# A change to a kernel

A Trainium2 kernel in raw Bass. Each change is traced through the code before it is run; then its result is given, and at the end why.

## The inputs

From the reference program:

~~~python
D_MODEL = 1024
BATCH = 1
SEQ = 256
DEPTH = 1
MEM_LEN = 256
HEAD_DIM = 64
MIX_WIDTH = D_MODEL
DA_WIDTH = MIX_WIDTH // 2
SB_WIDTH = MIX_WIDTH - DA_WIDTH
DA_HEADS = DA_WIDTH // (2 * HEAD_DIM)
DA_V = 2 * HEAD_DIM
SB_HEADS = SB_WIDTH // HEAD_DIM
DA_Q_COLS = DA_HEADS * 2 * HEAD_DIM
DA_K_COLS = DA_HEADS * 2 * HEAD_DIM
DA_V_COLS = DA_HEADS * DA_V
SB_COLS = SB_HEADS * HEAD_DIM
IN_COLS = DA_Q_COLS + DA_K_COLS + DA_V_COLS + 3 * SB_COLS
ROT_DIM = HEAD_DIM // 4
ROPE_THETA = 500000.0
X_HEADS = 4
X_HEAD_DIM = D_MODEL // X_HEADS
D_FF = 4 * D_MODEL
Q_BLOCK = 128
EPS = 1e-6
ROPE_THETA_2 = 10000.0
NORM_EPS = 1e-6
NEG = -1e30
NSA_HEADS = 12
NSA_KV_GROUPS = 3
NSA_HPG = NSA_HEADS // NSA_KV_GROUPS
CMP_BLOCK = 32
CMP_STRIDE = 16
CMP_HIDDEN = 256
SLC_BLOCK = 64
SLC_TOPK = 16
WIN_SIZE = 512
SLC_Q_BLOCK = 64
WIN_Q_BLOCK = 128
DIL_PAIRS = ((128, 1), (512, 4), (2048, 16))
DIL_GROUPS = len(DIL_PAIRS)
DIL_HPG = 4
DIL_HEADS = DIL_GROUPS * DIL_HPG
def setup_inputs(seed=0):
    out = dict(first_inputs(seed))
    for name, value in second_inputs(seed + 1).items():
        if name != "x":
            out[name + "_2"] = value
    return out
def setup_inputs(seed=0):
    import zlib
    import numpy as np
    out = dict(_drawn_inputs(seed))
    spreads = {}
    factors = {'lambda_k1': 3.127,
     'lambda_q2': 3.306,
     'g_subln': 4.834,
     'g_cross': 8.0,
     'g_mem': 8.0,
     'g_mlp': 3.211,
     'norm1_g_2': 7.557,
     'q_norm_a_2': 8.0,
     'k_norm_cmp_2': 8.0,
     'k_norm_slc_2': 8.0,
     'k_norm_win_2': 8.0,
     'cmp_k_pos_2': 5.913,
     'q_norm_b_2': 8.0,
     'k_norm_b_2': 8.0,
     'norm2_g_2': 8.825,
     'cmp_v_pos_2': 6.064}
    for name, (base, spread) in spreads.items():
        noise = np.random.default_rng([zlib.crc32(name.encode()), seed]).standard_normal(out[name].shape)
        drawn = base * np.exp(spread * noise) if base else spread * noise
        out[name] = __import__('jax').numpy.asarray(drawn.astype(out[name].dtype))
    for name, factor in factors.items():
        out[name] = (out[name] * factor).astype(out[name].dtype)
    return out
~~~

## The kernel

This version passes the check below. Parts that the changes do not touch are left out, as marked.

~~~python
import math
from contextlib import ExitStack
import numpy as np
import concourse.bass as bass
from concourse import mybir
D = 1024
S = 256
P = 128
NT = S // P
KT = D // P
HD = 64
EPS = 1e-6
# ... lines 13 to 20 left out
C_ID, C_TRI, C_ONE = 0, 128, 256
# ... lines 22 to 28 left out
def constants():
# ... lines 30 to 49 left out
    for g, (win, dil) in enumerate(DIL):
# ... lines 51 to 56 left out
def build(nc, a, out):
# ... lines 58 to 60 left out
    with ctx:
# ... lines 62 to 67 left out
        LO = [sb(f"w_lo{i}", [P, 4096], f32r) for i in range(2)]
        XH = [sb(f"x_hi{i}", [P, 2048], f32r) for i in range(2)]
        XL = [sb(f"x_lo{i}", [P, 2048], f32r) for i in range(2)]
        xn = sb("xn", [P, NT, D])
        h = sb("h", [P, NT, D])
        gbuf = [sb(f"gain{i}", [P, D]) for i in range(2)]
        cst = sb("cst", [P, C_SMALL])
        mbf = sb("mbf", [P, P + C_ALL - C_SMALL], bf16)
        AR = sb("arena", [P, 16712])
        ST = sb("small", [P, 1710])
        posi = sb("posi", [P, NT], i32)
        PS = ctx.enter_context(nc.psum_tensor("ps", [P, 4096], f32))
        st_at = [0]
        def small(n):
            st_at[0] += n
            assert st_at[0] <= 1710, st_at[0]
            return ST[:, st_at[0] - n:st_at[0]]
        def bank(b, n=1):
            return PS[:, 512 * b:512 * (b + n)]
        ident = cst[:, C_ID:C_ID + P]
        tri = cst[:, C_TRI:C_TRI + P]
        negones = cst[:, C_ONE:C_ONE + P]
        identb = mbf[:, 0:P]
        def maskb(col, n):
            return mbf[:, P + col - C_SMALL:P + col - C_SMALL + n]
        u_qa, u_ka, u_va, u_vs = (AR[:, 1024 * i:1024 * i + 1024].rearrange("p (t c) -> p t c", t=NT)
                                  for i in range(4))
        qaT, kaT, qsT, ksT = (AR[:, 4096 + 1024 * i:5120 + 1024 * i] for i in range(4))
        kmT = AR[:, 8192:10240]
        vm = AR[:, 10240:12288].rearrange("p (t c) -> p t c", t=NT)
        memx = vm
        pr1 = [AR[:, 12288 + 512 * i:12800 + 512 * i] for i in range(4)]
        sbz = [AR[:, 0:768], AR[:, 14336:15104]]
        sba = [AR[:, 768:1536], AR[:, 15104:15872]]
        comb1 = AR[:, 15872:16384]
        sq1 = AR[:, 12288:13312]
        qxT = AR[:, 0:2048]
        u2 = AR[:, 0:2 * GM].rearrange("p (t c) -> p t c", t=NT)
        qT = AR[:, 8520:10056]
        kT = AR[:, 10056:11592]
        qbT = AR[:, 11592:13128]
        kbT = AR[:, 13128:14664]
        kdup = [AR[:, 11592:12360], AR[:, 12360:13128]]
# ... lines 111 to 116 stand in the diff
        ta = AR[:, 14664:16200]
        act_q = AR[:, 14664:15688]
        comb2 = gbuf[1][:, 0:256]
        g45 = AR[:, 8520:9544]
        sq_junk = AR[:, 14664:15688]
        sqb = xn[:, :, :].rearrange("p t c -> p (t c)")[:, 0:1536]
        eps = small(1)
        marks = small(40)
        ss_n, y0_n, nr_n = small(14), small(14), small(14)
        t_nr1, t_nr2 = small(48), small(48)
        rstd_n = small(14)
        r45 = small(2)
        rB, diag = AR[:, 15688:15944], AR[:, 15944:16200]
        den, nmx = small(160), small(160)
        coef = small(4)
        lamv = AR[:, 14848:15104]
        lamp = AR[:, 15104:15232]
        lams = small(2)
        lame = small(2)
        nlam = small(1)
        gsub = small(128)
        ss_s, y0_s, rs_s = small(8), small(8), small(8)
        posf = small(2)
        ang = small(32)
        rn = small(32)
        scs = small(32)
        rp = AR[:, 14336:14848]
        gq = small(6 * 64)
        T1, T2 = gbuf[1][:, 256:384], gbuf[1][:, 384:512]
        ss_h, y0_h, rs_h = small(24), small(24), small(24)
        pe2 = small(32)
        vecs = small(128)
        w2sb = sb("w2sb", [P, 2, 2, 64])
        sgn = small(72)
        smax = small(24)
        cden = small(24)
        dl = [small(24) for _ in range(4)]
        d8 = [small(8) for _ in range(3)]
        cwork = gbuf[0][:, :]
# ... lines 156 to 163 stand in the diff
        x_loaded, mem_loaded, cst_loaded = sem("x_loaded"), sem("mem_loaded"), sem("cst_loaded")
        msk_loaded, misc_loaded = sem("msk_loaded"), sem("misc_loaded")
        gain_loaded = [sem(f"gain_loaded{i}") for i in range(7)]
        out_stored = sem("out_stored")
        hi_done = sem("hi_done")
        lo_done = sem("lo_done")
        lo_first = sem("lo_first")
        w1_loaded = sem("w1_loaded")
        raw_used = sem("raw_used")
        strip_done = sem("strip_done")
        evac_done = sem("evac_done")
        tb_done = sem("tb_done")
        tb_hi = sem("tb_hi")
        tb_evac = sem("tb_evac")
        xn_ready = sem("xn_ready")
        norm_sq = sem("norm_sq")
        norm_used = sem("norm_used")
        src_ready = sem("src_ready")
        masks_ready = sem("masks_ready")
        rope_arg = sem("rope_arg")
        rope_sin = sem("rope_sin")
        lam_arg, lam_exp = sem("lam_arg"), sem("lam_exp")
        qk_ready = sem("qk_ready")
        sc_done = sem("sc_done")
        mx_done = sem("mx_done")
        ex_done = sem("ex_done")
        tr_done = sem("tr_done")
        pt_done = sem("pt_done")
        pv_done = sem("pv_done")
        post_done = sem("post_done")
        sub_sq, sub_y0 = sem("sub_sq"), sem("sub_y0")
        z_done, z_ln = sem("z_done"), sem("z_ln")
        z_sp, z_cum, z_at, z_pv = sem("z_sp"), sem("z_cum"), sem("z_at"), sem("z_pv")
        up_evac = sem("up_evac")
        sq_ready = sem("sq_ready")
        a_hi, a_lo = sem("a_hi"), sem("a_lo")
        hn_sq, hn_ss, hn_y0, hn_done = sem("hn_sq"), sem("hn_ss"), sem("hn_y0"), sem("hn_done")
        at_ready, ge_arg, ge_exp, hid_ready = (sem("at_ready"), sem("ge_arg"), sem("ge_exp"),
                                               sem("hid_ready"))
        kc_ss, kc_y0, kc_ready = sem("kc_ss"), sem("kc_y0"), sem("kc_ready")
        sg_arg, sg_exp = sem("sg_arg"), sem("sg_exp")
        cs_arg, cs_exp, pc_ready = sem("cs_arg"), sem("cs_exp"), sem("pc_ready")
# ... lines 206 to 239 left out
        for c, mode in enumerate(("tok", "tok", "tok", "T", "T", "tok")):
            col_strip(a["w_in"], 512 * c, 512, mode, 0)
        for c in range(4):
            col_strip(a["w_xkv"], 512 * c, 512, "T" if c < 2 else "tok", 1)
        for c in range(2):
            row_strip([(a["w_out"], 512 * c), (a["w_out"], 512 * c + 256)], 0, 4 * c, c == 0, c == 1)
        for c in range(2):
            col_strip(a["w_xq"], 512 * c, 512, "T", 1)
# ... lines 248 to 251 left out
        IN2 = len(strips)
# ... lines 253 to 270 left out
        W1_PARTS = [(kT.rearrange("p (k n) -> p k n", n=256), "cmp_k_w1_2", 8, 6),
# ... lines 272 to 274 left out
                    (AR[:, 16200:16712].rearrange("p (k n) -> p k n", n=256), "cmp_v_w1_2", 12, 2),
                    (xn[:, 1, 512:1024].rearrange("p (k n) -> p k n", n=256), "cmp_v_w1_2", 14, 2)]
        half_of = {}
        for n, (_, _, s) in enumerate(halves):
# ... lines 279 to 282 left out
        for s, d in enumerate(strips):
            if d["mode"] in ("tok", "T"):
                d["pair"] = 2 * (turn % 2) if not 6 <= s <= 9 else 2 * (s == 7)
                turn += 1
                banks = [d["pair"], d["pair"] + 1]
# ... lines 288 to 292 left out
            if d["mode"] in ("tok", "T") or d["last"]:
# ... lines 294 to 297 left out
        BANKED = [s for s, d in enumerate(strips) if d.get("last")]
        GAIN_OF = {11: 2, 15: 3, IN2 + 16: 6}
        def yb_bank(b):
            return 4 + (TB_Y2 + 4 + b) % 4
# ... lines 302 to 307 left out
        for t, hs in [(0, (0, 1)), (0, (2, 3)), (1, (0,)), (1, (1,)), (1, (2,)), (1, (3,))]:
            w = P * (t + 1)
            segs = []
            for hh in hs:
                for c in range(2):
                    r = slice(64 * c, 64 * c + 64)
                    segs.append(dict(
                        row=64 * c, qk=[(qaT[r, 256 * hh + P * t:256 * hh + P * t + P], kaT[r, 256 * hh:256 * hh + w])],
                        mask=[(w - P, maskb(C_CAUS, P))],
                        v=[u_va[:, k, P * hh:P * hh + P] for k in range(t + 1)], vw=P))
            units.append(dict(kind="diff", t=t, hs=hs, w=w, segs=segs, pr=pr1))
        U_X = len(units)
        for t in range(NT):
            for pair in range(2):
                segs = []
                for hh in (2 * pair, 2 * pair + 1):
                    segs.append(dict(
                        row=0, qk=[(qxT[:, 256 * k + P * t:256 * k + P * t + P], kmT[:, 256 * k:256 * k + 256])
                            for k in (2 * hh, 2 * hh + 1)],
                        mask=[], v=[vm[:, k, 256 * hh:256 * hh + 256] for k in range(NT)], vw=256))
                units.append(dict(kind="cross", t=t, hs=(2 * pair, 2 * pair + 1), w=256, segs=segs, pr=pr1))
        U_A = len(units)
        for t in range(NT):
            w = P * (t + 1)
            n = 4 if t == 0 else 2
            for u in range(12 // n):
                hs = tuple(range(n * u, n * u + n))
                segs = []
                for hh in hs:
                    r = slice(64 * (hh % 2), 64 * (hh % 2) + 64)
                    g = hh // 4
                    segs.append(dict(
                        row=r.start, qk=[(qbT[r, 256 * (hh // 2) + P * t:256 * (hh // 2) + P * t + P],
                             kbT[r, 256 * (hh // 2):256 * (hh // 2) + w])],
                        mask=[(0, maskb(C_DIL + 384 * g + P * t, w))],
                        v=[u2[:, k, VB + 64 * hh:VB + 64 * hh + 64] for k in range(t + 1)], vw=64))
                units.append(dict(kind="dil", t=t, hs=hs, w=w, segs=segs, pr=pr2))
        U_N = len(units)
        for t in range(NT):
            w = P * (t + 1)
            for u in range(6 if t == 0 else 12):
                hs = (2 * u, 2 * u + 1) if t == 0 else (u,)
                segs = []
                for hh in hs:
                    r = slice(64 * (hh % 2), 64 * (hh % 2) + 64)
                    g = hh // 4
                    for b, vcol in ((0, VS), (1, VW)):
                        kc = 768 * b + 256 * g
                        segs.append(dict(
                            row=r.start, qk=[(qT[r, 256 * (hh // 2) + P * t:256 * (hh // 2) + P * t + P], kT[r, kc:kc + w])],
# ... lines 358 to 360 left out
        NU = len(units)
# ... lines 362 to 379 left out
        def _(sp):
# ... lines 381 to 384 left out
            for n, name in enumerate(("lambda_q1", "lambda_q2", "lambda_k1", "lambda_k2")):
                misc.append((lamv[:, 64 * n:64 * n + 64], a[name][0].partition_broadcast(P)))
            misc.append((gsub, a["g_subln"][0].partition_broadcast(P)))
            for n, name in enumerate(("q_norm_a_2", "k_norm_slc_2", "k_norm_win_2", "q_norm_b_2",
                                      "k_norm_b_2", "k_norm_cmp_2")):
                misc.append((gq[:, 64 * n:64 * n + 64], a[name][0].partition_broadcast(P)))
            for n, name in enumerate(("cmp_k_pos_2", "cmp_v_pos_2")):
                misc.append((vecs[16 * n:16 * n + 16, :], a[name][0].rearrange("(t q) d -> t (q d)", q=2)))
            for n, name in enumerate(("cmp_k_w2_2", "cmp_v_w2_2")):
# ... lines 394 to 396 left out
            for n, (src, size, s) in enumerate(halves):
                if n in W1_AT:
                    sp.wait_ge(norm_used, 4)
                    sp.wait_ge(tb_done, 32)
                    for dst, kv, k0, nk in W1_PARTS[2 * W1_AT.index(n):2 * W1_AT.index(n) + 2]:
                        src1 = a[kv][0].rearrange("(k p) n -> p k n", p=P)[:, k0:k0 + nk, :]
# ... lines 403 to 409 left out
                if n >= 3:
# ... lines 411 to 416 left out
                    elif n - 3 == RAW_W1:
                        sp.wait_ge(raw_used, 1)
# ... lines 419 to 425 left out
                if n == 4:
                    sp.dma_start(AR[:, 0:C_ALL - C_SMALL], a["cst"][:, C_SMALL:C_ALL]).then_inc(msk_loaded, 16)
# ... lines 428 to 430 left out
            for b in range(4):
                t, c = b // 2, slice(512 * (b % 2), 512 * (b % 2) + 512)
# ... lines 433 to 436 left out
        def _(pool):
            for s in range(NS):
# ... lines 439 to 451 left out
                for q, n in enumerate(half_of[s]):
# ... lines 453 to 455 left out
                    for i, (c0, c1) in enumerate(parts):
# ... lines 457 to 463 left out
        def _(act):
            chain = [0]
            def link(ins):
                chain[0] += 1
                ins.then_inc(act_step, 1)
                act.wait_ge(act_step, chain[0])
            def norm_stats(i, src):
                if i == 1:
                    act.wait_ge(norm_used, i)
                junk = AR[:, 4096:5120] if i == 0 else sq_junk
# ... lines 474 to 476 left out
                c = slice(2 * i, 2 * i + 2)
# ... lines 478 to 480 left out
            def hi(s, part=None):
# ... lines 482 to 485 left out
                for q, n in enumerate(half_of[s]):
# ... lines 487 to 492 left out
            tb = [0]
            fill = [0]
            def fill_hi():
                buf, done = FILLS[fill[0]]
                act.wait_ge(strip_done, done)
                for b in range(4):
                    t, kh = b // 2, b % 2
                    act.wait_ge(tb_done, tb[0] + 1)
                    dst = XH[buf][:, 1024 * kh:1024 * kh + 1024].rearrange("p (k u) -> p k u", u=S)
                    src = bank(4 + tb[0] % 4).rearrange("p (k u) -> p k u", u=P)
                    nc.scalar.activation(dst[:, :, P * t:P * t + P], src, ACT.Copy).then_inc(tb_hi, 1)
                    tb[0] += 1
                fill[0] += 1
            def exps(n):
# ... lines 507 to 512 left out
                for i in range(last + 1):
                    c = slice(u["w"] * i, u["w"] * i + u["w"])
# ... lines 515 to 528 left out
            act.wait_ge(tb_done, 4)
# ... lines 530 to 537 left out
            tb[0] += 4
# ... lines 539 to 545 left out
            for half in range(2):
                if half == 0:
                    hi(9, 0)
                js = (2 * half, 2 * half + 1)
# ... lines 550 to 558 left out
                if half == 0:
# ... lines 560 to 563 left out
                for j in (2 * half, 2 * half + 1):
# ... lines 565 to 568 left out
                hi(10 + half)
# ... lines 570 to 585 left out
            def mlp(base, a0, abuf, before):
                for i in range(2, 16):
                    hi(base + i)
                    for j in range(8):
                        if up_strip(0, j) == i - 2:
                            act.wait_ge(sq_ready, a0 + j + 1)
                            act.wait_ge(strip_done, down_strip(base, j - 2) + 1 if j >= 2 else before)
                            c = slice(1024 * (j % 2), 1024 * (j % 2) + 1024)
# ... lines 594 to 639 left out
            for n in range(U_A, NU):
# ... lines 641 to 651 left out
            tb[0] = TB_Y2
# ... lines 653 to 667 left out
        def _(dve):
# ... lines 669 to 672 left out
            def link(ins):
                chain[0] += 1
                ins.then_inc(dve_step, 1)
                dve.wait_ge(dve_step, chain[0])
# ... lines 677 to 692 left out
            tb = [0]
            fill = [0]
# ... lines 695 to 706 left out
            def fill_lo():
                buf, done = FILLS[fill[0]]
                dve.wait_ge(strip_done, done)
                for b in range(4):
                    t, kh = b // 2, b % 2
                    dve.wait_ge(tb_hi, 4 * fill[0] + b + 1)
                    c = slice(1024 * kh, 1024 * kh + 1024)
                    dst = XL[buf][:, c].rearrange("p (k u) -> p k u", u=S)[:, :, P * t:P * t + P]
                    sub = XH[buf][:, c].bitcast(f32).rearrange("p (k u) -> p k u", u=S)[:, :, P * t:P * t + P]
                    src = bank(4 + tb[0] % 4).rearrange("p (k u) -> p k u", u=P)
                    V.tensor_tensor(dst, src, sub, ALU.subtract).then_inc(tb_evac, 1)
                    tb[0] += 1
                fill[0] += 1
            def tb_take(fn, last=None):
                dve.wait_ge(tb_done, tb[0] + 1)
                fn(bank(4 + tb[0] % 4)).then_inc(tb_evac, 1)
                tb[0] += 1
                dve.wait_ge(tb_evac, tb[0])
            def evac(s, dst, scale=None, rows=None, rb=False):
                d = strips[s]
                dve.wait_ge(strip_done, s + 1)
                src = bank(d["pair"], 2)
# ... lines 729 to 746 left out
            def residual(s, gain):
                r = BANKED.index(s)
                for b in range(4):
                    t, c = b // 2, slice(512 * (b % 2), 512 * (b % 2) + 512)
# ... lines 751 to 765 left out
            def broadcast_rstd(i, dst):
                for t in range(NT):
                    x = V.tensor_scalar(diag[:, P * t:P * t + P], ident, rstd_n[:, 2 * i + t:2 * i + t + 1], None,
# ... lines 769 to 778 left out
            for b in range(4):
                t, c = b // 2, slice(512 * (b % 2), 512 * (b % 2) + 512)
# ... lines 781 to 788 left out
            V.tensor_copy(mbf[:, P:], AR[:, 0:C_ALL - C_SMALL]).then_inc(masks_ready, 1)
            V.tensor_copy(identb, ident).then_inc(masks_ready, 1)
# ... lines 791 to 835 left out
            for x, dst, scale in ((0, qaT, 0.125), (1, kaT, 1.0)):
                for b in range(2):
                    tb_take(lambda src: V.tensor_scalar(dst[:, 512 * b:512 * b + 512], src, scale, None, ALU.mult))
# ... lines 839 to 875 left out
            dve.wait_ge(tb_done, 8)
# ... lines 877 to 891 left out
            for half in range(2):
                for j in (2 * half, 2 * half + 1):
# ... lines 894 to 896 left out
                if half == 0:
                    sub_norm()
                evac(8 + half, vm[:, :, 512 * half:512 * half + 512])
# ... lines 900 to 925 left out
            def activate(j, done, a0, abuf, i=None):
# ... lines 927 to 937 left out
                c = slice(1024 * (j % 2), 1024 * (j % 2) + 1024)
# ... lines 939 to 986 left out
                link(V.tensor_tensor(va, va, vb, ALU.add))
                dve.wait_ge(hn_y0, i + 1)
                newton(rs_h[:, 0:2 * heads], ss_h[:, 0:2 * heads], y0_h[:, 0:2 * heads], HD)
                r = bc(rs_h[:, 0:2 * heads].rearrange("p (t m) -> p t m", t=NT).unsqueeze(3), [P, NT, heads, HD])
                for o in outs:
                    link(V.tensor_tensor(o, va, r, ALU.mult))
                signal(hn_done, 1)
            def u2_evac(c):
                evac(IN2 + c, u2[:, :, 512 * c:512 * c + strips[IN2 + c]["w"]], rows=r45)
            def dup_views(buf):
                v = buf.rearrange("p (t g d c) -> p t g d c", t=NT, g=3, d=2)
                return [v[:, :, :, 0, :], v[:, :, :, 1, :]]
            u2_evac(0)
            u2_evac(1)
            x = u2[:, :, QA:QA + 768].rearrange("p t (m c) -> p t m c", c=HD)
            head_norm(0, QA, 12, 0, [x])
            u2_evac(2)
            for kv, col in ((0, KC), (1, VC)):
                for o in dup_views(cdup[:, 768 * kv:768 * kv + 768]):
                    link(V.tensor_copy(o, u2[:, :, col:col + 192].rearrange("p t (g c) -> p t g c", g=3)))
            signal(at_ready, 1)
            u2_evac(3)
            gv = sgn.rearrange("p (t c) -> p t c", t=NT)
            V.tensor_scalar(gv, u2[:, :, GA:GA + 36], -80.0, None, ALU.max).then_inc(sg_arg, 1)
            tb_take(lambda src: V.tensor_copy(pe2, src[:, 0:32]))
            for b in range(3):
                dve.wait_ge(tb_done, tb[0] + 1)
                src = bank(4 + tb[0] % 4)
                link(V.tensor_copy(kc2[0:64, 512 * b:512 * b + 512], src[0:64, :]))
                V.tensor_copy(kc2[64:128, 512 * b:512 * b + 512].rearrange("p (g u) -> p g u", u=S)[:, :, 0:S - 1],
                              src[64:128, :].rearrange("p (g u) -> p g u", u=S)[:, :, 1:S]).then_inc(tb_evac, 1)
                tb[0] += 1
                dve.wait_ge(tb_evac, tb[0])
            for kv in range(2):
                at = AT[:, 720 * kv:720 * kv + 720].rearrange("p (y g c) -> p y g c", y=16, g=3)
                src = kc2[:, 768 * kv:768 * kv + 768].rearrange("p (g c y z) -> p y g c z", g=3, y=8, z=2)
                for th in range(2):
                    pe = pe2[:, 16 * kv + 8 * th:16 * kv + 8 * th + 8]
                    link(V.tensor_tensor(at[:, 8 * th:8 * th + 8], src[:, :, :, th:th + CMP_N, 0],
                                         bc(pe.unsqueeze(2).unsqueeze(2), [P, 8, 3, CMP_N]), ALU.add))
            signal(at_ready, 1)
            for b in range(3):
                tb_take(lambda src: V.tensor_scalar(qT[:, 512 * b:512 * b + 512], src, 0.125, None, ALU.mult))
# ... lines 1030 to 1035 stand in the diff
            link(V.tensor_tensor(hg, hg, hx, ALU.mult))
            V.tensor_scalar(hu, hg, -2.0 * math.sqrt(2.0 / math.pi), 80.0, ALU.mult, ALU.min).then_inc(ge_arg, 1)
            dve.wait_ge(ge_exp, 1)
            link(V.tensor_scalar(hu, hu, 1.0, None, ALU.add))
            link(V.reciprocal(hu, hu))
            V.tensor_tensor(hx, hx, hu, ALU.mult).then_inc(hid_ready, 1)
            u2_evac(5)
# ... lines 1043 to 1051 stand in the diff
            link(V.tensor_tensor(kt_, kcn, kcn, ALU.mult))
            V.tensor_reduce(ss_h[0:15, 0:3], kt_.rearrange("p (g c) -> p g c", g=3), AX.X, ALU.add).then_inc(kc_ss, 1)
            for b in range(3):
                tb_take(lambda src: V.tensor_copy(kT[:, 512 * b:512 * b + 512], src))
            dve.wait_ge(kc_y0, 1)
            newton(rs_h[0:15, 0:3], ss_h[0:15, 0:3], y0_h[0:15, 0:3], HD)
            k3 = kcn.rearrange("p (g c) -> p g c", g=3)
            link(V.tensor_tensor(k3, k3, bc(rs_h[0:15, 0:3].unsqueeze(2), [15, 3, HD]), ALU.mult))
            link(V.tensor_tensor(k3, k3, bc(gq[0:15, 320:384].unsqueeze(1), [15, 3, HD]), ALU.mult))
            kd = kcd.rearrange("p (g d c) -> p g d c", g=3, d=2)
            t3 = kt_.rearrange("p (g c) -> p g c", g=3)
            cc, sn = cst[0:15, C_KCC:C_KCC + 32], cst[0:15, C_KCS:C_KCS + 32]
            for z in range(2):
                mine, other = k3[:, :, 32 * z:32 * z + 32], k3[:, :, 32 - 32 * z:64 - 32 * z]
                link(V.tensor_tensor(t3[:, :, 0:32], mine, bc(cc.unsqueeze(1), [15, 3, 32]), ALU.mult))
                link(V.tensor_tensor(t3[:, :, 32:64], other, bc(sn.unsqueeze(1), [15, 3, 32]), ALU.mult))
                for d in range(2):
                    link(V.tensor_tensor(kd[:, :, d, 32 * z:32 * z + 32], t3[:, :, 0:32], t3[:, :, 32:64],
                                         ALU.add if z else ALU.subtract))
            signal(kc_ready, 1)
# ... lines 1072 to 1078 stand in the diff
            dve.wait_ge(sg_exp, 1)
            link(V.tensor_scalar(sgn, sgn, 1.0, None, ALU.add))
            link(V.reciprocal(sgn, sgn))
            s4 = scb[:, :].rearrange("p (t m c) -> p t m c", t=NT, m=12)
            s3 = scb[:, :].rearrange("p (s c) -> p s c", c=CMP_N)
            cma = cst[:, C_CMA:C_CMA + 30].rearrange("p (t c) -> p t c", t=NT)
            cmm = cst[:, C_CMM:C_CMM + 30].rearrange("p (t c) -> p t c", t=NT)
            tb_take(lambda src: V.tensor_tensor(
                s4, src[:, 0:384].rearrange("p (t m c) -> p t m c", t=NT, m=12)[:, :, :, 0:15],
                bc(cma.unsqueeze(2), [P, NT, 12, CMP_N]), ALU.add))
            link(V.tensor_reduce(smax, s3, AX.X, ALU.max))
            V.tensor_tensor(s3, s3, bc(smax.unsqueeze(2), [P, 24, CMP_N]), ALU.subtract).then_inc(cs_arg, 1)
            link(V.memset(pc, 0.0))
            dve.wait_ge(cs_exp, 1)
            link(V.tensor_reduce(cden, s3, AX.X, ALU.add))
            link(V.reciprocal(cden, cden))
            g4 = sgn.rearrange("p (t m b) -> p t m b", t=NT, b=3)
            c3 = cden.rearrange("p (t m) -> p t m", t=NT)
            link(V.tensor_tensor(c3, c3, g4[:, :, :, 0], ALU.mult))
            link(V.tensor_tensor(s4, s4, bc(cmm.unsqueeze(2), [P, NT, 12, CMP_N]), ALU.mult))
            V.tensor_tensor(pc.rearrange("p (s c) -> p s c", c=32)[:, :, 0:15], s3,
                            bc(cden.unsqueeze(2), [P, 24, CMP_N]), ALU.mult).then_inc(pc_ready, 1)
            u2_evac(8)
            tb_take(lambda src: V.tensor_copy(pcT[:, 0:512], src))
            tb_take(lambda src: V.tensor_copy(pcT[:, 512:768], src[:, 0:256]))
            signal(pc_ready, 1)
            for b in range(3):
                t, c = divmod(512 * b, 768)
                if c + 512 <= 768:
                    tb_take(lambda src: V.tensor_copy(xn[:, t, c:c + 512], src))
                else:
                    dve.wait_ge(tb_done, tb[0] + 1)
                    src = bank(4 + tb[0] % 4)
                    link(V.tensor_copy(xn[:, t, c:768], src[:, 0:768 - c]))
                    V.tensor_copy(xn[:, t + 1, 0:c + 512 - 768], src[:, 768 - c:512]).then_inc(tb_evac, 1)
                    tb[0] += 1
                    dve.wait_ge(tb_evac, tb[0])
            for b in range(3):
                tb_take(lambda src: V.tensor_scalar(qbT[:, 512 * b:512 * b + 512], src, 0.125, None, ALU.mult))
            for b in range(3):
                tb_take(lambda src: V.tensor_copy(kbT[:, 512 * b:512 * b + 512], src))
            def post_nsa(n, u):
                k = len(u["segs"])
# ... lines 1122 to 1140 left out
            def gate_evac(g):
                s = IN2 + 9 + g
                dve.wait_ge(strip_done, s + 1)
                src = bank(strips[s]["pair"], 2).rearrange("p (t c) -> p t c", t=NT)
# ... lines 1145 to 1165 left out
            def hook2(i):
# ... lines 1167 to 1175 left out
                if i == NU:
# ... lines 1177 to 1180 left out
            unit_loop(U_A, NU, lambda n, u: (post_nsa if u["kind"] == "nsa" else post_dil)(n, u), hook2)
# ... lines 1182 to 1184 left out
            for b in range(4):
                t, n = b // 2, b % 2
                bank_wait(3, b)
                c = slice(512 * n, 512 * n + 512)
# ... lines 1189 to 1201 left out
        def _(pe):
            T = nc.tensor
            tb = [0]
# ... lines 1205 to 1209 left out
            def switch_rows(last):
                row_n[0] += 1
                last.then_inc(row_step, 1)
                pe.wait_ge(row_step, row_n[0])
            def three(dst, xh, xl, wh, wl, start, stop, w_stationary):
                pairs = [(xh, wh), (xh, wl), (xl, wh)] if not w_stationary else [(xh, wh), (xl, wh), (xh, wl)]
                for i, (x, w) in enumerate(pairs):
                    l, r = (w, x) if w_stationary else (x, w)
                    last = T.matmul(dst, l, r, start=start and i == 0, stop=stop and i == 2)
# ... lines 1219 to 1224 left out
            def strip(s, first=0, last=None, fill_waits={}, i=None):
# ... lines 1226 to 1244 left out
                b0 = 4 + 2 * (d["j"] % 2) if m == "up" else d.get("pair", 0)
                for n_step, (o, k) in enumerate(steps[first:last]):
                    if n_step in fill_waits:
                        pe.wait_ge(tb_evac, fill_waits[n_step])
# ... lines 1249 to 1259 left out
                    elif m in ("T", "up"):
# ... lines 1261 to 1279 left out
            def tb_bank():
                n = tb[0]
                if n >= 4:
                    pe.wait_ge(tb_evac, n - 3)
                tb[0] += 1
                return bank(4 + n % 4)
            def fill(k, posts={}):
                for b in range(4):
                    if b in posts:
                        pe.wait_ge(post_done, posts[b])
                    t, kh = b // 2, b % 2
                    pe.wait_ge(xn_ready, 4 * fills[0] + b + 1)
                    dst = tb_bank()
                    for q in range(4):
                        c = P * (4 * kh + q)
                        last = T.transpose(dst[:, P * q:P * q + P], xn[:, t, c:c + P], ident)
                    last.then_inc(tb_done, 1)
                fills[0] += 1
            def broadcast_rstd(dst):
                bcasts[0] += 1
                pe.wait_ge(diag_ready, 2 * bcasts[0])
                T.matmul(dst[:, 0:S], negones, diag, start=True, stop=True).then_inc(rb_done, 1)
            def head_T(src, n_pairs):
                for b in range(n_pairs // 2):
                    dst = tb_bank()
                    for q in range(4):
                        pair, t = 2 * b + q // 2, q % 2
                        last = T.transpose(dst[:, P * q:P * q + P], src(pair, t), ident)
                    last.then_inc(tb_done, 1)
            def unit_loop(n0, n1, hook):
                for i in range(n0, n1 + 2):
                    if i < n1:
# ... lines 1312 to 1315 left out
                        for si, sg in sorted(enumerate(u["segs"]), key=lambda e: e[1]["row"]):
                            if rows is not None and sg["row"] != rows:
# ... lines 1318 to 1322 left out
                            rows = sg["row"]
                            dst = bank(4 + i % 2)[:, u["w"] * si:u["w"] * si + u["w"]]
                            nq = len(sg["qk"])
                            for x, (q, k) in enumerate(sg["qk"]):
                                last = T.matmul(dst, q, k, start=x == 0, stop=x == nq - 1 and not sg["mask"])
                            for c, m in sg["mask"]:
                                last = T.matmul(dst[:, c:c + m.shape[1]], identb, m, start=False, stop=True)
# ... lines 1330 to 1332 left out
                    if n0 <= i - 1 < n1:
# ... lines 1334 to 1336 left out
                        for q in range(4):
                            last = T.transpose(bank(6)[:, P * q:P * q + P],
                                               units[i - 1]["pr"][(i - 1) % 2][:, P * q:P * q + P], ident)
                        last.then_inc(tr_done, 1)
                    if i - 2 >= n0:
# ... lines 1342 to 1348 left out
                        for si, sg in enumerate(u["segs"]):
                            for k in range(nk):
                                c = u["w"] * si + P * k
                                last = T.matmul(bank(7)[:, sg["vw"] * si:sg["vw"] * si + sg["vw"]],
                                                pt[:, c:c + P], sg["v"][k], start=k == 0, stop=k == nk - 1)
                        last.then_inc(pv_done, 1)
            def row_strips(s):
                strip(s, fill_waits={0: tb[0] - 3, 8: tb[0] - 1})
                pe.wait_ge(tb_evac, tb[0])
                strip(s + 1)
            def mlp_products(s0, s1):
                strip(s0)
                broadcast_rstd(bank(0))
                strip(s0 + 1)
                pe.wait_ge(rb_taken, bcasts[0])
                strip(s0 + 2)
                with pe.Fori(0, MLP_TURNS) as i:
                    for s in range(s0 + 3, s0 + 7):
                        strip(s, i=i)
                ups[0] += 2 * (MLP_TURNS - 1)
                a_n[0] += 2 * (MLP_TURNS - 1)
                strip(s1 - 1)
            pe.wait_ge(cst_loaded, 16)
            fill(0)
            strip(0, fill_waits={0: tb[0] - 2, 8: tb[0]})
            strip(1)
            strip(2)
            strip(3)
            broadcast_rstd(bank(4))
            pe.wait_ge(rb_taken, 1)
            fill(1)
            pe.wait_ge(qk_ready, 2)
            for u in (u_qa, u_ka):
                head_T(lambda pair, t: u[:, t, P * pair:P * pair + P], 4)
            strip(4)
            strip(5)
            pe.wait_ge(masks_ready, 2)
            pe.wait_ge(tb_evac, tb[0])
            pe.wait_ge(evac_done, strips[2]["evac"])
            def hook1(i):
                strip(6 + i // 4, 8 * (i % 4), 8 * (i % 4) + 8)
            unit_loop(0, U_X, hook1)
            def z_scores(j):
# ... lines 1392 to 1394 left out
                for hh in range(2):
                    if hh:
                        switch_rows(last)
                    r = slice(64 * hh, 64 * hh + 64)
                    for kt in range(2):
                        w = S - P * kt
                        c = 512 * kt + w * hh
                        T.matmul(b[:, c:c + w], ksT[r, S * j + P * kt:S * j + P * kt + P],
                                 qsT[r, S * j + P * kt:S * j + S], start=hh == 0, stop=True, skip_group_check=True)
                        last = T.matmul(b[:, c:c + P], identb, maskb(C_STR, P), start=False, stop=True,
                                        skip_group_check=True)
                last.then_inc(z_done, 1)
            def z_sums(j):
                pe.wait_ge(z_sp, j + 1)
                b, sp = bank(4 + 2 * (j % 2), 2), sbz[j % 2]
                for hh in range(2):
                    T.matmul(b[:, S * hh:S * hh + S], tri, sp[:, S * hh:S * hh + S], start=False, stop=True,
                             skip_group_check=True)
                    T.matmul(b[:, S * hh + P:S * hh + S], negones, sp[:, 512 + P * hh:512 + P * hh + P],
                             start=False, stop=True, skip_group_check=True)
                    last = T.matmul(b[:, 512 + P * hh:512 + P * hh + P], tri, sp[:, 512 + P * hh:512 + P * hh + P],
                                    start=False, stop=True, skip_group_check=True)
                last.then_inc(z_cum, 1)
            def z_out(j):
                pe.wait_ge(z_at, j + 1)
                w = sba[j % 2]
                for hh in range(2):
                    c = 64 * (2 * j + hh)
                    T.matmul(bank(2)[:, c:c + 64], w[:, S * hh:S * hh + P], u_vs[:, 0, c:c + 64], start=True, stop=True)
                    T.matmul(bank(3)[:, c:c + 64], w[:, S * hh + P:S * hh + S], u_vs[:, 0, c:c + 64],
                             start=True, stop=False)
                    last = T.matmul(bank(3)[:, c:c + 64], w[:, 512 + P * hh:512 + P * hh + P],
# ... lines 1427 to 1429 left out
            for half in range(2):
                z_scores(2 * half)
                z_scores(2 * half + 1)
                strip(8 + half, 0, 12)
                z_sums(2 * half)
                z_sums(2 * half + 1)
                strip(8 + half, 12)
                pe.wait_ge(evac_done, strips[7]["evac"])
                z_out(2 * half)
                z_out(2 * half + 1)
            fill(2)
            row_strips(10)
            fill(3)
            pe.wait_ge(tb_evac, tb[0])
            strip(12)
            broadcast_rstd(bank(7))
            strip(13)
            pe.wait_ge(evac_done, strips[13]["evac"])
            unit_loop(U_X, U_A, lambda i: None)
            fill(4, {3: U_A})
            row_strips(14)
            fill(5)
            pe.wait_ge(tb_evac, tb[0])
            mlp_products(MLP1, IN2)
            pe.wait_ge(up_evac, 8)
            fill(6)
            strip(IN2, fill_waits={0: tb[0] - 2, 8: tb[0]})
            for c in range(1, 4):
                strip(IN2 + c)
            dst = tb_bank()
            pe.wait_ge(misc_loaded, 16 * 16)
            T.transpose(dst[:, 0:32], vecs[0:32, :], ident[0:32, 0:32]).then_inc(tb_done, 1)
            pe.wait_ge(at_ready, 1)
            cd = [cdup[:, 768 * i:768 * i + 768].rearrange("p (t g c) -> p t g c", t=NT, g=3) for i in range(2)]
            head_T(lambda pair, t: cd[pair // 3][:, t, pair % 3, :], 6)
            pe.wait_ge(hn_done, 1)
            head_T(lambda pair, t: u2[:, t, QA + P * pair:QA + P * pair + P], 6)
            strip(IN2 + 4)
            pe.wait_ge(at_ready, 2)
            dst = tb_bank()
            pe.wait_ge(w1_loaded, 16 * len(W1_PARTS))
            raw_wait(pe, RAW_W1)
# ... lines 1472 to 1488 stand in the diff
                for g in range(3):
                    for i in range(1 if kv == 0 else 4):
                        o = dst[32 * i:32 * i + 15, 256 * kv + 64 * g:256 * kv + 64 * g + 64]
                        for half in range(2):
                            c = 90 * kv + 45 * half + 15 * g
                            last = T.matmul(o, hx[:, c:c + 15], w2sb[:, kv, half, :], start=half == 0, stop=half == 1)
            last.then_inc(tb_done, 1)
            pe.wait_ge(hn_done, 3)
            kd = [b.rearrange("p (t g c) -> p t g c", t=NT, g=3) for b in kdup]
            head_T(lambda pair, t: kd[pair // 3][:, t, pair % 3, :], 6)
            strip(IN2 + 6)
            pe.wait_ge(kc_ready, 1)
            dst = tb_bank()
            for g in range(3):
                last = T.transpose(dst[:, 16 * g:16 * g + 15], kcd[:, P * g:P * g + P], ident[0:15, 0:15])
            last.then_inc(tb_done, 1)
# ... lines 1505 to 1519 stand in the diff
            for lo4, hi4 in ((0, 4), (4, 6)):
                dst = tb_bank()
                for q in range(lo4, hi4):
                    last = T.transpose(dst[:, P * (q - lo4):P * (q - lo4) + P], pc[:, P * q:P * q + P], ident)
                last.then_inc(tb_done, 1)
# ... lines 1525 to 1542 stand in the diff
            pe.wait_ge(hn_done, 5)
            head_T(lambda pair, t: u2[:, t, KB + P * pair:KB + P * pair + P], 6)
            pe.wait_ge(tb_evac, tb[0])
            def hook2(i):
                k = (i - U_A) % 14
                if i - U_A < 28:
                    strip(IN2 + 11 + (i - U_A) // 14, 16 * k // 14, 16 * (k + 1) // 14)
            unit_loop(U_A, NU, hook2)
            assert tb[0] == TB_Y2, tb[0]
            fill(7, {2: NU})
            row_strips(IN2 + 13)
            fill(8)
            row_strips(IN2 + 15)
            fill(9)
            pe.wait_ge(tb_evac, tb[0])
            mlp_products(MLP2, NS)
def _pieces():
    rest, out = 2 * math.pi, []
    for bits in (8, 9, 9):
        e = math.floor(math.log2(rest))
        q = 2.0 ** (e - bits + 1)
        p = math.floor(rest / q) * q
        out.append(p)
        rest -= p
# ... lines 1567 to 1573 stand in the diff
        "cmp_k_pos_2", "cmp_k_w1_2", "cmp_k_w2_2", "cmp_v_pos_2", "cmp_v_w1_2", "cmp_v_w2_2",
        "q_norm_b_2", "k_norm_b_2", "w_o_a_2", "w_o_b_2", "w_out_2", "norm2_g_2", "w_up_2", "w_down_2"]
def kernel(**inputs):
    import numpy as _np
    import concourse.bacc as _bacc
    from concourse import mybir as _mybir
    from concourse.bass_utils import run_bass_kernel_spmd as _run
    nc = _bacc.Bacc("TRN2", target_bir_lowering=False, num_devices=1, dynamic_dma_scratch_size=1024)
    arrays, aps = {}, {}
    for name in _INS:
        v = _np.ascontiguousarray(inputs[name])
        arrays[f"in_{name}"] = v
        aps[name] = nc.dram_tensor(f"in_{name}", v.shape, _mybir.dt.from_np(v.dtype), kind="ExternalInput").ap()
    arrays["in_cst"] = constants()
    aps["cst"] = nc.dram_tensor("in_cst", arrays["in_cst"].shape, _mybir.dt.float32, kind="ExternalInput").ap()
    out = nc.dram_tensor("out", (1, S, D), _mybir.dt.float32, kind="ExternalOutput").ap()
    build(nc, aps, out)
    r = _run(nc, [arrays], core_ids=[0])
    return r.results[0]["out"]
~~~

## The check

Each version is built for the chip and then run in the instruction-level simulator with its race detector on. The run must end, and the outputs must be finite and agree with the reference within bounds. A version can fail by a data race, a semaphore race, a deadlock, NaN or inf, wrong values, a read of memory that it has not written, or a refusal by the build. The simulator fills memory that was never written with NaN and refuses most reads of bytes that still belong to an earlier tile.

## Change 1, to the kernel above

~~~diff
--- before.py
+++ after.py
@@ -111,6 +111,7 @@
         cdup = AR[:, 13128:14664]
         kc2 = AR[:, 11592:13128]
         AT = AR[:, 13128:14568]
+        vcB = AR[:, 13128:13896]
         pc = AR[:, 11592:12360]
         pcT = AR[:, 12360:13128]
         pr2 = [AR[:, 14664 + 512 * i:15176 + 512 * i] for i in range(4)]
@@ -156,8 +157,8 @@
         hx, hu, hg = cwork[:, 0:180], cwork[:, 180:360], cwork[:, 360:540]
         kcn = cwork[0:15, 0:192]
         kcd = cwork[0:15, 192:576]
-        vcr = cwork[:, 576:768]
-        kcT = cwork[:, 768:816]
+        kcB = cwork[:, 576:672]
+        hrow = cwork[:, 768:1024]
         ktmp = cwork[:, 816:1008]
         scb = gbuf[1][:, 512:872]
         raw_loaded = [sem(f"raw_loaded{i}") for i in range(3)]
@@ -1030,6 +1031,13 @@
             head_norm(1, KS, 3, 1, dup_views(kdup[0]))
             head_norm(2, KW, 3, 2, dup_views(kdup[1]))
             u2_evac(4)
+            dve.wait_ge(tb_done, tb[0] + 1)
+            src = bank(4 + tb[0] % 4)
+            link(V.tensor_copy(hrow[0:45, :], src[0:45, 0:256]))
+            V.tensor_copy(hrow[64:109, :], src[64:109, 0:256]).then_inc(tb_evac, 1)
+            tb[0] += 1
+            V.memset(vcB, 0.0)
+            V.memset(kcB, 0.0)
             tb_take(lambda src: V.tensor_copy(hx, src[:, 0:180]))
             link(V.tensor_tensor(hg, hx, hx, ALU.mult))
             link(V.tensor_scalar(hg, hg, 0.044715, 1.0, ALU.mult, ALU.add))
@@ -1043,9 +1051,11 @@
             dve.wait_ge(tb_done, tb[0] + 1)
             src = bank(4 + tb[0] % 4)
             link(V.tensor_copy(kcn, src[0:15, 0:192]))
+            vg = vcB.rearrange("p (g i c) -> p g i c", g=3, i=4)
+            vsrc = src[:, 256:448].rearrange("p (g c) -> p g c", g=3)
             for i in range(3):
-                link(V.tensor_copy(vcr[32 * i:32 * i + 15, :], src[32 * i:32 * i + 15, 256:448]))
-            V.tensor_copy(vcr[96:111, :], src[96:111, 256:448]).then_inc(tb_evac, 1)
+                link(V.tensor_copy(vg[32 * i:32 * i + 15, :, i, :], vsrc[32 * i:32 * i + 15]))
+            V.tensor_copy(vg[96:111, :, 3, :], vsrc[96:111]).then_inc(tb_evac, 1)
             tb[0] += 1
             dve.wait_ge(tb_evac, tb[0])
             kt_ = ktmp[0:15, :]
@@ -1072,7 +1082,13 @@
             x = u2[:, :, QB:QB + 768].rearrange("p t (m c) -> p t m c", c=HD)
             head_norm(3, QB, 12, 3, [x])
             u2_evac(6)
-            tb_take(lambda src: V.tensor_copy(kcT[:, :], src[:, 0:48]))
+            dve.wait_ge(tb_done, tb[0] + 1)
+            src = bank(4 + tb[0] % 4)[:, 0:48].rearrange("p (g c) -> p g c", g=3)[:, :, 0:15]
+            kb = kcB.rearrange("p (g z c) -> p g z c", g=3, z=2)
+            link(V.tensor_copy(kb[0:64, :, 0, 0:15], src[0:64]))
+            V.tensor_copy(kb[64:128, :, 1, 0:15], src[64:128]).then_inc(tb_evac, 1)
+            tb[0] += 1
+            dve.wait_ge(tb_evac, tb[0])
             signal(kc_ready, 1)
             head_norm(4, KB, 12, 4, [u2[:, :, KB:KB + 768].rearrange("p t (m c) -> p t m c", c=HD)])
             u2_evac(7)
@@ -1472,17 +1488,23 @@
             w1 = [[RAW[RAW_W1 % 3][:, 256 * k:256 * k + 256] for k in range(8)], []]
             for place, name, _, nk in W1_PARTS:
                 w1[name == "cmp_v_w1_2"] += [place[:, k, :] for k in range(nk)]
+            for k in range(16):
+                for kv in range(2):
+                    last = T.matmul(dst[64 * kv:64 * kv + 45, 0:256], AT[:, 720 * kv + 45 * k:720 * kv + 45 * k + 45],
+                                    w1[kv][k], start=k == 0, stop=k == 15)
+                    if k == 7 and kv == 0:
+                        last.then_inc(raw_used, 1)
+            last.then_inc(tb_done, 1)
+            strip(IN2 + 5, 0, 8)
+            pe.wait_ge(tb_evac, tb[0])
+            dst = tb_bank()
             for kv in range(2):
+                r = slice(64 * kv, 64 * kv + 45)
                 for half in range(2):
-                    o = dst[:, 90 * kv + 45 * half:90 * kv + 45 * half + 45]
-                    for k in range(16):
-                        w = w1[kv][k][:, P * half:P * half + P]
-                        last = T.matmul(o, w, AT[:, 720 * kv + 45 * k:720 * kv + 45 * k + 45],
-                                        start=k == 0, stop=k == 15)
-                if kv == 0:
-                    last.then_inc(raw_used, 1)
+                    c = 90 * kv + 45 * half
+                    last = T.transpose(dst[:, c:c + 45], hrow[r, P * half:P * half + P], ident[r, 64 * kv:64 * kv + 45])
             last.then_inc(tb_done, 1)
-            strip(IN2 + 5)
+            strip(IN2 + 5, 8)
             pe.wait_ge(hid_ready, 1)
             dst = tb_bank()
             for kv in range(2):
@@ -1505,15 +1527,11 @@
             strip(IN2 + 7)
             pe.wait_ge(kc_ready, 2)
             dst = tb_bank()
-            for odd in range(2):
-                if odd:
-                    switch_rows(last)
-                for hh, t in [(hh, t) for hh in range(odd, 12, 2) for t in range(NT)]:
-                    r = slice(64 * (hh % 2), 64 * (hh % 2) + 64)
-                    c = 16 * (12 * t + hh)
-                    q = qT[r, 256 * (hh // 2) + P * t:256 * (hh // 2) + P * t + P]
-                    last = T.matmul(dst[:, c:c + 15], q, kcT[r, 16 * (hh // 4):16 * (hh // 4) + 15],
-                                    start=True, stop=True)
+            for t in range(NT):
+                for pair in range(6):
+                    c = 16 * (12 * t + 2 * pair)
+                    last = T.matmul(dst[:, c:c + 32], qT[:, 256 * pair + P * t:256 * pair + P * t + P],
+                                    kcB[:, 32 * (pair // 2):32 * (pair // 2) + 32], start=True, stop=True)
             last.then_inc(tb_done, 1)
             strip(IN2 + 8)
             pe.wait_ge(pc_ready, 1)
@@ -1525,18 +1543,11 @@
             strip(IN2 + 9)
             pe.wait_ge(pc_ready, 2)
             dsts = [tb_bank() for _ in range(3)]
-            for row in range(4):
-                if row:
-                    switch_rows(last)
-                for b, dst in enumerate(dsts):
-                    for q in (row, row + 4):
-                        t, hh = divmod(8 * b + q, 12)
-                        r = slice(32 * row, 32 * row + 15)
-                        g = hh // 4
-                        last = T.matmul(dst[:, 64 * q:64 * q + 64], pcT[r, P * (3 * t + g):P * (3 * t + g) + P],
-                                        vcr[r, 64 * g:64 * g + 64], start=True, stop=True)
-                    if row == 3:
-                        last.then_inc(tb_done, 1)
+            for b, dst in enumerate(dsts):
+                for q in (2 * b, 2 * b + 1):
+                    last = T.matmul(dst[:, 256 * (q % 2):256 * (q % 2) + 256], pcT[:, P * q:P * q + P],
+                                    vcB[:, 256 * (q % 3):256 * (q % 3) + 256], start=True, stop=True)
+                last.then_inc(tb_done, 1)
             pe.wait_ge(hn_done, 4)
             head_T(lambda pair, t: u2[:, t, QB + P * pair:QB + P * pair + P], 6)
             strip(IN2 + 10)
@@ -1567,7 +1578,7 @@
     return out + [float(np.float32(rest))]
 TWO_PI = _pieces()
 PI_LOW = float(np.nextafter(np.float32(math.pi), np.float32(0)))
-TB_Y2 = 57
+TB_Y2 = 58
 _INS = ["x", "mem", "positions", "g_mix", "w_in", "lambda_q1", "lambda_k1", "lambda_q2", "lambda_k2",
         "g_subln", "w_out", "g_cross", "g_mem", "w_xq", "w_xkv", "w_xo", "g_mlp", "w_up", "w_down",
         "g_final", "norm1_g_2", "w_in_2", "q_norm_a_2", "k_norm_cmp_2", "k_norm_slc_2", "k_norm_win_2",
~~~

### Trace

1. Hunks in order.
 - `vcB = AR[:, 13128:13896]` is added over `AT`, `cdup` and `kbT`.
 - `vcr` and `kcT` go. `kcB` takes `cwork` 576:672 and `hrow` takes 768:1024, over `ktmp` 816:1008.
 - DVE copies a new PSUM bank into `hrow` in two parts, adds one to `tb_evac`, and zeroes `vcB` and `kcB`.
 - DVE writes the value vectors into `vcB` as blocks per head.
 - DVE writes the compressed keys into `kcB` as blocks per row half.
 - PE swaps the w1 product's operands (output rows 0:45 and 64:109), splits `strip(IN2 + 5)` at 8, and adds four transposes into another bank.
 - The score matmuls use all 128 rows with `kcB`; one `switch_rows` goes.
 - The value matmuls use all 128 rows with `vcB`; three `switch_rows` calls go.
 - `TB_Y2` goes from 57 to 58.

2. The w1 product. Each matmul has K=128 and M=45; `dst[0:45]` is written for kv=0 and `dst[64:109]` for kv=1, alternating over k. Do two open groups in one bank clear each other's bits? Start flags occur at k=0, kv=0 then kv=1. The Trainium skill's PSUM page puts the cleared region at the bank times the written quadrants: partitions 0-63 for the first, 64-127 for the second. They are disjoint, and different column tiles may share a bank. `raw_used` is raised on kv=0, k=7, the last of the eight slices of `RAW[RAW_W1 % 3]`. Matmuls complete in program order, so that release covers every read of the raw buffer.

3. `hrow` and the overlay. DVE waits on `tb_done` of the product, raised by kv=1, k=15. Every read of `AT` has ended then, so `V.memset(vcB, 0.0)` does not overwrite live data. `hrow[0:45]` is written under `link`, and `hrow[64:109]` raises `tb_evac`; PE waits `pe.wait_ge(tb_evac, tb[0])` before the transposes. Rows 45:64 and 109:128 are not written by these two copies, but the transposes name only `r = slice(64 * kv, 64 * kv + 45)`. `ktmp` is written only after DVE has waited for the transposes' `tb_done`.

4. Does the split strip block? PE issues steps 0-7, then waits for the `hrow` evacuation. DVE before that needs, besides the waits inside the two `head_norm` calls, `u2_evac(4)`, whose strip was issued earlier, and the product's `tb_done`. Nothing on the DVE side needs strip IN2+5 there; `u2_evac(5)` comes later. No cycle appears in these lines.

5. The four transposes. For kv=0 the input is `hrow[0:45, ...]` with `ident[0:45, 0:45]`; for kv=1 it is `hrow[64:109, ...]` with `ident[64:109, 64:109]`. The identities are right. Outputs are columns 0, 45, 90 and 135 of one `dst`, on all 128 partitions. The first two run in array rows starting at 0, the last two in rows starting at 64.
 Are the two row tiles ordered? Between half=1 of kv=0 and half=0 of kv=1 there is no instruction, and no `switch_rows(last)`. The Trainium skill's PSUM page says different row tiles may not access one PSUM bank at the same time, that software must synchronise them, and that disjoint columns do not help. Tiles in different row groups run concurrently on TensorE; issue order does not separate their writes. Elsewhere `z_scores` makes exactly this separation with `if hh: switch_rows(last)`, which waits on `row_step`. The sole increment here is `tb_done`, on the last transpose. So transposes 2 and 3 write one bank from two row tiles unordered: a PSUM bank conflict.

6. `vcB`. Memset of 768 columns, then `vg[32*i:32*i+15, :, i, :]` for i=0..2 and `vg[96:111, :, 3, :]`. DVE waits on later DVE increments (`tb_take`, `link`) lie between the memset and these copies. With q=3t+g, the lhsT is `pcT[:, P*q:...]`, whose rows 32i:32i+15 hold head i, with zeros from `pc` elsewhere. Output column 64i of block q is head slot 4q+i = 12t+4g+i, as the evacuation expects. `kbT` overwrites `vcB` only after that product's `tb_done`. Each block has K=128, so dropping three row switches here loses nothing.

7. `kcB`. For g, columns 32g:32g+15 hold rows 0:64 and 32g+16:32g+31 hold rows 64:128; the rest is zero. For pair=5, `pair // 2` = 2 and c=16(12t+10), giving heads 10 and 11. The source read skips the unwritten sixteenth column. `kc_ready` reaches 2 through `signal` after the waited second copy. The removed switch is not needed, as every matmul uses all rows.

8. `TB_Y2`. One bank is added and the constant rises by one, so the assertion holds. Does any code depend on the count modulo 4? `fill(4, {3: U_A})` starts at tb = 4+4+4+4+4 = 20: banks 4, 5, 6, 7, so key 3 guards bank 7, the bank that holds the units' value products. `fill(7, {2: NU})` formerly started at 57: banks 5, 6, 7, 4, so key 2 guarded bank 7. Now it starts at 58: banks 6, 7, 4, 5. Bank 7 is reached at b=1, while `post_done` NU is awaited only at b=2. Whether `xn_ready` for b=1 already follows the last unit's read of bank 7 lies in omitted DVE lines. This is a possible second conflict; `yb_bank` itself follows the constant.

9. Weighing. The conflict met first is in step 5: kv=0 and kv=1 transposes write one bank from row tiles 0 and 64 with no wait, on every schedule. Step 8's displaced guard on bank 7 comes later and depends on unseen lines, but it would be the same kind of failure. The data layout and the semaphore counts otherwise hold. The forecast is an unordered PSUM access reported as a race.

Verdict before the run: it fails with a data race (chance of passing: 9 in 100).

### Result

The version failed with a data race.

~~~text
PsumBankConflict: PSUM bank conflict (core 0): PE WRITE(ps) and the earlier PE WRITE(ps) both use PSUM bank 4, partitions 0-31, and nothing orders them: the earlier instruction is PE instruction #2870 and engine PE is only synchronized with PE instructions through #2844. PSUM collision: two Tensor Engine matmuls from different row tiles (stationary operands at SBUF partitions 0 and 64, tiling mode 64x128) write the same PSUM bank quadrant (partitions 0-127 and 0-127) without ordering. The PE array runs different row tiles of one tiling mode concurrently; on trn2 this is NRT error 1004 (PSUM_COLLISION) at 4 or more fp32 columns per matmul and silently wrong sums at 1-2 columns.
Prior Instruction I-5664 :  PE Matmult out=[dt.float32@ps_set+2093:[[4096, 128], [1, 45]]] in=[dt.float32@cst_set:[[644, 45], [1, 45]], dt.float32@gain0_set+896:[[1024, 45], [1, 128]]] start_tensor_calc=True stop_tensor_calc=True is_transpose=True tile_size=(64, 128) tile_position=(0, 0) 
Current Instruction I-5665 :  PE Matmult out=[dt.float32@ps_set+2138:[[4096, 128], [1, 45]]] in=[dt.float32@cst_set+41280:[[644, 45], [1, 45]], dt.float32@gain0_set+66304:[[1024, 45], [1, 128]]] start_tensor_calc=True stop_tensor_calc=True is_transpose=True tile_size=(64, 128) tile_position=(64, 0) 
~~~

## Trying a fix

Step 5 found it: I-5664 at tile (0, 0) is kv=0, half=1; I-5665 at (64, 0) is kv=1, half=0. Both write bank 4. The patch supplies a `switch_rows(last)` wait between them, and mends step 8's displaced bank 7 guard in `fill(7, {2: NU})`.

~~~diff
--- before.py
+++ after.py
@@ -1500,4 +1500,6 @@
             dst = tb_bank()
             for kv in range(2):
+                if kv:
+                    switch_rows(last)
                 r = slice(64 * kv, 64 * kv + 45)
                 for half in range(2):
@@ -1561,5 +1563,5 @@
             unit_loop(U_A, NU, hook2)
             assert tb[0] == TB_Y2, tb[0]
-            fill(7, {2: NU})
+            fill(7, {1: NU})
             row_strips(IN2 + 13)
             fill(8)
~~~

The kv=0 transpose raises `row_step` on completion and PE waits for it before row tile 64 writes the bank. `tb_done` stays on the final transpose, so bank counts do not change. With `TB_Y2` at 58, key 1 guards bank 7; the earlier wait needs only the last unit's post step, so a deadlock is unlikely. The main risk is a fault in left-out code that depends on the shifted bank rotation, or an unlinked memset. Chance of passing: 80 in 100.

The patched version passed the check.

The run confirms that one `switch_rows(last)` orders the two row tiles and that the moved guard neither deadlocks nor breaks the result; the patched version was not run on a chip. It cures the fault. The switch gives up only the overlap between the kv=0 and kv=1 transposes; the `fill` edit makes trip b=1, and no longer b=2, wait for the last unit's post step. No run tested the `fill` edit alone, and the DVE lines that would decide it are left out, so its need is unproven. Its key 1 is again a literal that a change of `TB_Y2` modulo 4 would displace.

## Why change 1 failed

The Trainium skill's PSUM page gives the deciding rule: different row tiles may not access one PSUM bank at the same time, software must order them, and disjoint columns do not help. Before the change no transposes stood here: the w1 product, with operands on all 128 rows, wrote the layout of `hx` directly. A chip would be harmed: at 45 fp32 columns the rule gives error 1004 (not run here).

The trace in hindsight. Step 5 decided it, naming transposes 2 and 3, the row tiles, the single bank and the absent `switch_rows(last)`. Recounting gives index 39 for the w1 product, index 40 for the transposes and a total of 58, so the constant fits.

Step 8 rests partly on left-out lines. Its arithmetic holds: from 58 the banks run 6, 7, 4, 5, so key 2 no longer guards bank 7. The patched version uses key 1, which restores that guard. Whether the old key would have raced was not run.

To carry over. When matmuls or transposes of one tiling mode take operands from different start partitions and write the same PSUM bank quadrant, check that a completed wait or an explicit drain stands at each change of row tile. When a bank is added to a rotation, recount which trip of any hard-coded guard meets the guarded bank.
